# A change to a kernel

A Trainium2 kernel in Tile. Each change is traced through the code before it is run; then its result is given, and at the end why.

## The inputs

From the reference program:

~~~python
D_MODEL = 2048
BATCH = 1
SEQ = 256
DEPTH = 1
POOL_WIDTH = D_MODEL // 4
POOL_WINDOWS = (2, 4, 8, 16)
N_POOL_GROUPS = len(POOL_WINDOWS)
POOL_GROUP = POOL_WIDTH // N_POOL_GROUPS
RWKV_WIDTH = D_MODEL - POOL_WIDTH
HEAD_SIZE = 64
N_RWKV_HEADS = RWKV_WIDTH // HEAD_SIZE
DECAY_LORA = 64
AAA_LORA = 64
GATE_LORA = 224
RWKV_IN = 3 * RWKV_WIDTH + DECAY_LORA + AAA_LORA + GATE_LORA
IN_WIDTH = POOL_WIDTH + RWKV_IN
D_FF = 5632
MACARON_WEIGHT = 0.5
N_SUBLAYERS = 3
N_MOD = 3
NORM_EPS = 1e-6
LN_X_EPS = 1e-5 * HEAD_SIZE
kernel_name = 'hybrid_pool_rwkv7_macaron_block'
_drawn_inputs = setup_inputs
def setup_inputs(seed: int = 0) -> dict:
    key = jax.random.key(seed)
    ks = jax.random.split(key, 32)
    f32 = jnp.float32
    L, D = DEPTH, D_MODEL
    def nrm(k, shape, scale):
        return jax.random.normal(k, shape, f32) * scale
    return {
        'x': nrm(ks[0], (BATCH, SEQ, D), 1.0),
        'c': nrm(ks[1], (BATCH, D), 1.0),
        'w_ada': nrm(ks[2], (L, D, N_SUBLAYERS * N_MOD * D), 0.1 * D ** -0.5),
        'b_ada': nrm(ks[3], (L, N_SUBLAYERS * N_MOD * D), 0.02),
        'norm_pre': 1.0 + nrm(ks[4], (L, N_SUBLAYERS, D), 0.05),
        'norm_post': 1.0 + nrm(ks[5], (L, N_SUBLAYERS, D), 0.05),
        'ffn1_w_gate': nrm(ks[6], (L, D, D_FF), D ** -0.5),
        'ffn1_w_up': nrm(ks[7], (L, D, D_FF), D ** -0.5),
        'ffn1_w_down': nrm(ks[8], (L, D_FF, D), D_FF ** -0.5),
        'w_in': nrm(ks[9], (L, D, IN_WIDTH), D ** -0.5),
        'mu_shift': jax.random.uniform(ks[10], (L, RWKV_IN), f32, 0.0, 1.0),
        'pool_w': nrm(ks[11], (L, N_POOL_GROUPS, POOL_GROUP, POOL_GROUP), POOL_GROUP ** -0.5),
        'pool_scale': 1.0 + nrm(ks[12], (L, POOL_WIDTH), 0.1),
        'w0': jax.random.uniform(ks[13], (L, RWKV_WIDTH), f32, -6.0, 1.0),
        'w2': nrm(ks[14], (L, DECAY_LORA, RWKV_WIDTH), 0.1 * DECAY_LORA ** -0.5),
        'a0': nrm(ks[15], (L, RWKV_WIDTH), 0.1),
        'a2': nrm(ks[16], (L, AAA_LORA, RWKV_WIDTH), 0.5 * AAA_LORA ** -0.5),
        'g2': nrm(ks[17], (L, GATE_LORA, RWKV_WIDTH), GATE_LORA ** -0.5),
        'k_k': 0.85 + nrm(ks[18], (L, RWKV_WIDTH), 0.05),
        'k_a': 1.0 + nrm(ks[19], (L, RWKV_WIDTH), 0.05),
        'r_k': nrm(ks[20], (L, N_RWKV_HEADS, HEAD_SIZE), 0.1),
        'lnx_w': 1.0 + nrm(ks[21], (L, RWKV_WIDTH), 0.05),
        'lnx_b': nrm(ks[22], (L, RWKV_WIDTH), 0.02),
        'w_out': nrm(ks[23], (L, D, D), D ** -0.5),
        'ffn2_w_gate': nrm(ks[24], (L, D, D_FF), D ** -0.5),
        'ffn2_w_up': nrm(ks[25], (L, D, D_FF), D ** -0.5),
        'ffn2_w_down': nrm(ks[26], (L, D_FF, D), D_FF ** -0.5),
    }
def setup_inputs(seed=0):
    import zlib
    import numpy as np
    out = dict(_drawn_inputs(seed))
    spreads = {}
    factors = {'w2': 8.0, 'k_k': 2.977, 'lnx_b': 5.743}
    for name, (base, spread) in spreads.items():
        noise = np.random.default_rng([zlib.crc32(name.encode()), seed]).standard_normal(out[name].shape)
        drawn = base * np.exp(spread * noise) if base else spread * noise
        out[name] = jnp.asarray(drawn.astype(out[name].dtype))
    for name, factor in factors.items():
        out[name] = (out[name] * factor).astype(out[name].dtype)
    return out
~~~

## The kernel

This version passes the check below. Parts that the changes do not touch are left out, as marked.

~~~python
from contextlib import ExitStack
import numpy as np
import concourse.bacc as bacc
import concourse.bass as bass
import concourse.tile as tile
from concourse import mybir
from concourse.bass_utils import run_bass_kernel_spmd
F32 = mybir.dt.float32
F32R = mybir.dt.float32r
AF = mybir.ActivationFunctionType
ALU = mybir.AluOpType
PSUM = bass.MemoryType.PSUM
P = 128
T = 256
D = 2048
KD = D // P
DFF = 5632
EPS = 1e-6
LN_EPS = 1e-5 * 64
FF_GROUPS = (12, 12, 12, 8)
FF_OUTER = 6
# ... lines 22 to 28 left out
NC = T // C
B = 8
LEVEL0 = B.bit_length() - 1
LOG_DECAY = -float(np.exp(-0.5))
CONST_LAYOUT = (("ident", P), ("blocks", P), ("center", C), ("tri", P), ("gmask", P),
                ("lmask", 6 * C), ("eye", C), ("recip", 4 * 16),
                ("same", P), ("bmask", C // B), ("imask", B))
def constant_pack():
# ... lines 37 to 40 left out
    for i in range(6):
        s = 1 << i
        levels.append((q == j) | ((q // (2 * s) == j // (2 * s)) & (q % (2 * s) >= s) & (j % (2 * s) < s)))
    recip = np.concatenate([1.0 / np.minimum(np.arange(1, 17), w) for w in POOL_WINDOWS])
    parts = {
        "ident": p == f,
# ... lines 47 to 51 left out
        "eye": q == j,
        "recip": np.broadcast_to(recip, (P, 64)),
        "same": p // B == f // B,
        "bmask": q // B == np.arange(C // B)[None, :],
        "imask": q % B == np.arange(B)[None, :],
    }
    return np.ascontiguousarray(np.concatenate([parts[k].astype(np.float32) for k, _ in CONST_LAYOUT], 1))
class Block:
    def __init__(self, ctx, tc, I, out):
        self.ctx, self.tc, self.nc, self.I, self.out = ctx, tc, tc.nc, I, out
        pool = lambda name, bufs, **kw: ctx.enter_context(tc.tile_pool(name=name, bufs=bufs, **kw))
# ... lines 63 to 68 stand in the diff
        return f"{s}_{self.uid}"
    def tile(self, pool, shape, dt=F32, tag=None, **kw):
        return pool.tile(shape, dt, tag=tag, name=self.name(tag), **kw)
    def constants(self):
        nc, const = self.nc, self.const
        width = sum(w for _, w in CONST_LAYOUT)
        ct = self.tile(const, [P, width], tag="consts")
        nc.sync.dma_start(ct, self.I["consts"])
        at = 0
        for key, w in CONST_LAYOUT:
            setattr(self, key, ct[:, at:at + w])
            at += w
        self.ones = self.tile(const, [P, P], tag="ones")
        nc.vector.memset(self.ones, 1.0)
        self.eps = self.tile(const, [P, 1], tag="eps")
        nc.vector.memset(self.eps, EPS)
        self.ln_eps = self.tile(const, [P, 1], tag="ln_eps")
        nc.vector.memset(self.ln_eps, LN_EPS)
    def load_columns(self, groups):
# ... lines 88 to 90 left out
        for key, ap in groups:
            n = ap.shape[0] // P
            off = 0
            while off < n:
                take = min(n - off, P - used)
                cur.append((key, ap, off, take, used))
                used += take
                off += take
                if used == P:
                    sets.append((cur, used))
                    cur, used = [], 0
        if cur:
            sets.append((cur, used))
        with self.tc.tile_pool(name="psc", bufs=2, space=PSUM) as psc, \
                self.tc.tile_pool(name="stage", bufs=2) as stage:
            for si, (items, used) in enumerate(sets):
                st = self.tile(stage, [P, P], tag="stage")
                for key, ap, off, take, at in items:
                    nc.sync.dma_start(st[at:at + take, :],
                                      ap[off * P:(off + take) * P].rearrange("(n p) -> n p", p=P))
                ps = self.tile(psc, [P, P], tag="psc")
                nc.tensor.transpose(ps[:, :used], st[:used, :], self.ident[:used, :used])
                ct = self.tile(self.const, [P, P], tag=f"cols{si}")
                nc.vector.tensor_copy(ct[:, :used], ps[:, :used])
                for key, ap, off, take, at in items:
                    self.col.setdefault(key, []).append((off, take, ct, at))
                if any(it[0] == "a0" for it in items):
                    ng = self.tile(self.const, [P, P], tag=f"ng{si}")
                    nc.vector.tensor_scalar(ng[:, :used], ct[:, :used], -1.0, None, ALU.mult)
                    for key, ap, off, take, at in items:
# ... lines 121 to 127 left out
        for off, take, ct, at in self.col[key]:
# ... lines 129 to 132 left out
        for off, take, ct, at in self.col[key]:
# ... lines 134 to 136 left out
    def load(self, w, kt0, nkt, c0, nc_, tag="raw", bufs=None):
        raw = self.tile(self.raws, [P, nkt, nc_], tag=tag, **({"bufs": bufs} if bufs else {}))
        self.nc.sync.dma_start(
            raw, w[kt0 * P:(kt0 + nkt) * P, c0:c0 + nc_].rearrange("(k p) c -> p k c", p=P))
        return raw
    def split(self, raw):
        nc = self.nc
        shape = list(raw.shape)
        hi = self.tile(self.split_pool, shape, F32R, tag="hi")
        lo = self.tile(self.split_pool, shape, F32R, tag="lo")
        with self.tc.high_priority():
            nc.scalar.copy(hi, raw)
            nc.vector.tensor_tensor(lo, raw, hi.bitcast(F32), ALU.subtract)
        return hi, lo
    def mm3(self, ps, hi, lo, x, start, stop):
        nc = self.nc
        nc.tensor.matmul(ps, hi, x[:, 0, :], start=start, stop=False)
        nc.tensor.matmul(ps, hi, x[:, 1, :], start=False, stop=False)
        nc.tensor.matmul(ps, lo, x[:, 0, :], start=False, stop=stop)
# ... lines 156 to 160 left out
    def ada_step(self, psum):
# ... lines 162 to 166 left out
        if k4 == 0:
            self.acc = [self.tile(self.accs, [P, 512], tag="acc") for _ in cols]
        for half in range(2):
            raws = [self.load(self.I["w_ada"], 4 * k4 + 2 * half, 2, v * D + q * 512, 512, "ada", self.ada_bufs)
                    for v, q in cols]
            for i in range(2):
                k = 4 * k4 + 2 * half + i
                ck = self.csilu[:, k:k + 1]
                for raw, acc in zip(raws, self.acc):
                    if k == 0:
                        nc.vector.tensor_scalar(acc, raw[:, i, :], ck, None, ALU.mult)
                    else:
                        nc.vector.scalar_tensor_tensor(acc, raw[:, i, :], ck, acc, ALU.mult, ALU.add)
        if k4 == 3:
            for (v, q), acc in zip(cols, self.acc):
                ps = self.tile(psum, [P, 512], tag="mm")
                for j in range(4):
                    nc.tensor.transpose(ps[:, j * P:(j + 1) * P], acc[:, j * P:(j + 1) * P], self.ident)
                m = self.mod[:, v, 4 * q:4 * q + 4]
                nc.vector.tensor_reduce(m, ps.rearrange("p (j t) -> p j t", j=4), mybir.AxisListType.X, ALU.add)
                for a, n_, ap in self.columns("b_ada", v * KD + 4 * q, 4):
                    nc.vector.tensor_tensor(m[:, a:a + n_], m[:, a:a + n_], ap, ALU.add)
# ... lines 189 to 199 left out
    def ln_exp(self, *args, **kw):
        a = self.nc.scalar.activation(*args, **kw)
        self.tc.add_manual_dep(
            a.ins, self.table.ins.name,
            mybir.DependencyInfo(mybir.DependencyClass.NoSync, mybir.DependencyReason.DATA),
            reason="activation table")
        return a
    def rsqrt(self, out, x, v, tmp, scale, bias):
        nc = self.nc
        if x is not None:
            nc.vector.tensor_scalar(v, x, scale, bias, ALU.mult, ALU.add)
        self.ln_exp(out, v, AF.Ln)
        self.ln_exp(out, out, AF.Exp, scale=-0.5)
# ... lines 213 to 218 stand in the diff
        nc.vector.tensor_tensor(block[:, 0, :], block[:, 0, :], block[:, 1, :], ALU.add)
        nc.tensor.matmul(ps, self.ones, block[:, 0, :], start=first, stop=last)
# ... lines 221 to 227 stand in the diff
        for q in range(4):
            sq = self.work()
            self.nc.scalar.activation(sq, self.xT[:, 4 * q:4 * q + 4, :], AF.Square)
            self.sums(ps, sq, q == 0, q == 3)
# ... lines 232 to 238 stand in the diff
            nc.vector.scalar_tensor_tensor(gs[:, a:a + n], self.mod[:, 3 * s + 1, 4 * q + a:4 * q + a + n], 1.0, ap,
                                           ALU.add, ALU.mult)
# ... lines 241 to 253 stand in the diff
        for a, n, ap in self.columns("norm_post", s * KD, KD):
            nc.vector.scalar_tensor_tensor(g[:, a:a + n], self.mod[:, 3 * s + 2, a:a + n], 1.0, ap,
                                           ALU.add, ALU.mult)
# ... lines 257 to 287 stand in the diff
            nc.vector.tensor_tensor(t, r, szz, ALU.mult)
            nc.vector.scalar_tensor_tensor(t, sxz, 2.0, t, ALU.mult, ALU.add)
# ... lines 290 to 300 stand in the diff
            block(q)
            for i, (w, c0, n, outs, parts) in enumerate(loads):
                raw = self.load(w, 4 * q, 4, c0, n)
                tick(q, i)
                nk = min(4, piece // n)
                if parts is not None:
                    banks = [outs() for _ in range(n // (2 * P))]
                    row = [(i * P, banks[i // 2][:, i % 2, :], i % 2 == 0, i % 2 == 1) for i in range(n // P)]
                else:
                    row = outs
                for pc in range(0, 4, nk):
                    hi, lo = self.split(raw[:, pc:pc + nk, :])
                    for off, ps, first, last in row:
                        for k in range(nk):
                            kt = 4 * q + pc + k
                            cs = slice(off, off + P)
                            start, stop = (pc + k == 0, pc + k == 3) if parts is not None else (kt == 0, kt == KD - 1)
                            self.mm3(ps, hi[:, k, cs], lo[:, k, cs], self.hT[:, kt], first and start, last and stop)
                if parts is not None:
                    for i, ps in enumerate(banks):
                        part = parts[:, 2 * i:2 * i + 2, :]
                        if q == 0:
                            nc.scalar.copy(part, ps)
                        else:
                            nc.vector.tensor_tensor(part, part, ps, ALU.add)
    def ffn(self, wg, wu, wd, every, mm, actp, block, outer_tick, spill, post_begin):
        nc = self.nc
        chunk = 0
        def tick(more=True):
            nonlocal chunk
            chunk += 1
            if more and chunk % every == 0:
                self.ada_step(mm)
        def act(gate, up):
            nonlocal last
            s = self.tile(actp, [P, T], tag="silu", bufs=2)
            last = nc.scalar.activation(s, gate, AF.Silu)
            nc.vector.tensor_tensor(s, s, up, ALU.mult)
            a = self.tile(actp, [P, 2, T], F32R, tag="act")
            nc.scalar.copy(a[:, 0, :], s)
            nc.vector.tensor_tensor(a[:, 1, :], s, a[:, 0, :].bitcast(F32), ALU.subtract)
            acts.append(a)
        last = None
        acts = []
        pss = [[self.tile(mm, [P, 2, T], tag="mm") for _ in range(FF_OUTER // 2)] for _ in range(2)]
        pick = lambda which, f: pss[which][f // 2][:, f % 2, :]
        loads = []
        for f in range(0, FF_OUTER, 4):
            for which, w in enumerate((wg, wu)):
                n = min(4, FF_OUTER - f)
                loads.append((w, f * P, n * P, [(i * P, pick(which, f + i), i % 2 == 0, i % 2 == 1)
                                                for i in range(n)], None))
        for f in range(0, spill, 2):
            for which, w in enumerate((wg, wu)):
                part = 2 * f + 2 * which
                loads.append((w, (FF_OUTER + f) * P, 2 * P, lambda: self.tile(mm, [P, 2, T], tag="mm"),
                              self.yT[:, part:part + 2, :]))
        self.outer(loads, block, outer_tick, 1024)
        for f in range(FF_OUTER):
            act(pick(0, f), pick(1, f))
        for f in range(spill):
            at = 2 * (f - f % 2) + f % 2
            act(self.yT[:, at, :], self.yT[:, at + 2, :])
        f0 = 0
        for gi, n in enumerate(FF_GROUPS):
            for f in range(f0 if gi else FF_OUTER + spill, f0 + n, 2):
                pss = []
                for w in (wg, wu):
                    ps = [self.tile(mm, [P, 2, T], tag="mm")[:, 0, :] for _ in range(2)]
                    pss.append(ps)
                    for kc in range(2):
                        raw = self.load(w, 8 * kc, 8, f * P, 2 * P)
                        tick()
                        for pc in range(2):
                            hi, lo = self.split(raw[:, 4 * pc:4 * pc + 4, :])
                            for c in range(2):
                                for k in range(4):
                                    kt = 8 * kc + 4 * pc + k
                                    cs = slice(c * P, (c + 1) * P)
                                    self.mm3(ps[c], hi[:, k, cs], lo[:, k, cs], self.hT[:, kt],
# ... lines 381 to 410 stand in the diff
        nc = self.nc
        with self.tc.tile_pool(name="psx", bufs=4, space=PSUM) as psx:
            for tt in range(2):
                raw = self.load(self.I["x"], tt, 1, 0, D)[:, 0, :]
                for q in range(4):
                    ps = self.tile(psx, [P, 512], tag="psx")
                    for j in range(4):
                        nc.tensor.transpose(ps[:, j * P:(j + 1) * P], raw[:, (4 * q + j) * P:(4 * q + j + 1) * P],
# ... lines 419 to 457 stand in the diff
            self.ada_step(self.mm)
    def mixer(self, ctx):
        nc, tc, I = self.nc, self.tc, self.I
        pool = lambda name, bufs, **kw: ctx.enter_context(tc.tile_pool(name=name, bufs=bufs, **kw))
        self.chunks = 0
        self.mm = pool("mmx", 2, space=PSUM)
        self.pa = pool("pa", 1, space=PSUM)
        self.w1 = pool("w1", 1)
        self.w2p = pool("w2p", 2)
        self.work = lambda: self.tile(self.w2p, [P, 4, T], tag="G", bufs=3)
        w_in = I["w_in"]
        lora0 = POOL_WIDTH + 3 * R
        xw = self.tile(self.w1, [C + 1, T], tag="xw")
        xa = self.tile(self.w1, [P, T], tag="xa")
        xg = self.tile(self.w1, [P, 2, T], tag="xg")
        nc.vector.memset(xw[C:C + 1, :], 1.0)
        last = []
        def lora(i, ps):
            if i == 0:
                self.shift(xa, ps, "mu_shift", 36)
                last.append(nc.scalar.activation(xw[:C, :], xa[:C, :], AF.Tanh))
            else:
                key, j = (("mu_shift", 37), ("mu_tail", 0))[i - 1]
                t = self.tile(self.small, [P, T], tag="t1", bufs=4)
                self.shift(t, ps, key, j)
                last.append(nc.scalar.activation(xg[:, i - 1, :], t, AF.Sigmoid))
        state, rkv = {}, {}
        def take(which, j, ps):
            t = self.tile(self.w2p, [P, T], tag="rkv"[which], bufs=4)
            self.shift(t, ps, "mu_shift", which * NP + j)
            rkv[j, which] = t
        def stage(n):
            if n - 2 in state:
                self.rwkv_b(n - 2, state[n - 2])
            if n - 1 in state:
                self.rwkv_m(n - 1, state[n - 1])
        bank = lambda tag: self.tile(self.pa, [P, 2, T], tag=tag)
        banks = [bank(t) for t in ("sa", "ga", "pb", "zb", "sb")]
        loads = [(w_in, lora0, 352, [(0, banks[0][:, 0, :], True, False), (P, banks[0][:, 1, :], False, True),
                                     (352 - P, banks[1][:, 0, :], True, True)], None)]
# ... lines 498 to 504 stand in the diff
        self.xw, self.xa, self.xg = xw, xa, xg
        for i in range(2):
            for which in range(3):
                take(which, i, banks[2 + which][:, i, :])
        for g in range(NP // 2):
            lw = self.load_lora(g)
            if g:
                for which in range(3):
                    self.dense(w_in, POOL_WIDTH + which * R + g * 2 * P, 2, self.hT,
                               lambda i, ps: take(which, 2 * g + i, ps))
            for i in range(2):
                j = 2 * g + i
                stage(j)
                state[j] = self.rwkv_a(j, *(rkv[j, w] for w in range(3)), lw, i)
        stage(NP)
        stage(NP + 1)
        for h in range(2):
            self.dense(w_in, h * 2 * P, 2, self.hT, lambda i, ps: self.pool_branch(2 * h + i, ps))
        for k in range(KD):
            y = self.yT[:, k, :]
            nc.scalar.copy(self.hT[:, k, 0, :], y)
# ... lines 526 to 536 stand in the diff
        PAD = 16
        pw = self.tile(self.w2p, [P, P], tag="pool_w", bufs=1)
        nc.sync.dma_start(pw, self.I["pool_w"][i])
        work = self.tile(self.w2p, [P, 2, NC, P], tag="G", bufs=3).rearrange("p a c t -> p (a c t)")
        u, *s = [work[:, n * (PAD + T):(n + 1) * (PAD + T)] for n in range(3)]
        for t in [u] + s:
            nc.vector.memset(t[:, :PAD], 0.0)
        nc.scalar.copy(u[:, PAD:], ps)
        cur, step = u, 1
        while step < win:
            nxt = s[0] if cur is not s[0] else s[1]
            nc.vector.tensor_tensor(nxt[:, PAD:], cur[:, PAD:], cur[:, PAD - step:PAD + T - step], ALU.add)
            cur, step = nxt, 2 * step
        pooled = s[0] if cur is not s[0] else s[1]
        head, rest = slice(PAD, PAD + 16), slice(PAD + 16, PAD + T)
        nc.vector.scalar_tensor_tensor(pooled[:, rest], cur[:, rest], 1.0 / win, u[:, rest], ALU.mult, ALU.subtract)
        nc.vector.tensor_tensor(pooled[:, head], cur[:, head], self.recip[:, i * 16:(i + 1) * 16], ALU.mult)
# ... lines 554 to 556 left out
        nc.scalar.activation(self.yT[:, i, :], po, AF.Copy, scale=self.column("pool_scale", i))
    def load_lora(self, g):
        nc, I = self.nc, self.I
        cs = slice(g * 2 * P, (g + 1) * 2 * P)
        w2 = self.tile(self.w2p, [C + 1, 2 * P], tag="lw2")
        a2 = self.tile(self.w2p, [P, 2 * P], tag="la2")
        g2 = self.tile(self.w2p, [P, 2, 2 * P], tag="lg2")
        nc.sync.dma_start(w2[:C, :], I["w2"][:, cs])
        nc.sync.dma_start(w2[C:C + 1, :], I["w0"][cs].rearrange("(n p) -> n p", n=1))
        nc.sync.dma_start(a2[C:, :], I["a2"][:, cs])
        nc.sync.dma_start(g2[:, 0, :], I["g2"][:P, cs])
        nc.vector.memset(g2[:32, 1, :], 0.0)
        nc.sync.dma_start(g2[32:, 1, :], I["g2"][P:, cs])
        return w2, a2, g2
    def rwkv_a(self, j, r, k, v, lw, i):
        nc = self.nc
        w2, a2, g2 = lw
        cs = slice(i * P, (i + 1) * P)
        hs = (slice(0, C), slice(C, P))
        t1 = lambda: self.tile(self.small, [P, T], tag="t1", bufs=4)
# ... lines 577 to 579 left out
        ps = sa()
        for tt in range(2):
            nc.tensor.matmul(ps[:, tt * P:(tt + 1) * P], self.xw[:, tt * P:(tt + 1) * P], w2[:, cs],
                             start=True, stop=True)
        nc.tensor.matmul(ps[:, T:], a2[C:, cs], self.xa[C:, :], start=True, stop=True)
        e = self.tile(self.w2p, [P, 2 * T], tag="sig", bufs=1)
        self.ln_exp(e[:, :T], ps[:, :T], AF.Exp, scale=-1.0)
        self.ln_exp(e[:, T:], ps[:, T:], AF.Exp, scale=-1.0, bias=self.column("-a0", j))
        self.ln_exp(e, e, AF.Ln, bias=1.0)
        self.ln_exp(e, e, AF.Exp, scale=-1.0)
# ... lines 590 to 592 left out
        nc.scalar.activation(sq, k, AF.Square, scale=k_k)
        ps = sa()
        L, ns = ps[:, :T], ps[:, T:]
        for tt in range(2):
# ... lines 597 to 602 left out
        self.ln_exp(Wi, L, AF.Exp, scale=-1.0)
# ... lines 604 to 609 left out
        nc.scalar.activation(kp, a, AF.Identity, bias=self.column("1-k_a", j), scale=self.column("k_a", j))
# ... lines 611 to 620 left out
        G = self.tile(self.w2p, [P, 2, NC, P], tag="G", bufs=3)
# ... lines 622 to 634 left out
        ps = sa()[:, :T]
        nc.tensor.matmul(ps, self.blocks, rk, start=True, stop=True)
# ... lines 637 to 639 left out
    def rwkv_m(self, j, st):
# ... lines 641 to 645 left out
        zb = lambda: self.tile(self.pa, [P, 512], tag="zb")
# ... lines 647 to 657 left out
        ps = pb()[:, :NC * B * B]
        nc.tensor.matmul(ps, self.same, dg.rearrange("p c s t -> p (c s t)"), start=True, stop=True)
        ps = ps.rearrange("p (c s t) -> p c s t", c=NC, s=B)
        x = self.tile(self.w1, [P, NC, B], tag="x")
        nc.vector.tensor_copy(x, self.imask.unsqueeze(1).broadcast_to([P, NC, B]))
        for s_ in range(B - 1):
            n = B - 1 - s_
            tmp = self.tile(self.w1, [P, NC, B], tag="xt")
# ... lines 666 to 670 left out
        ps = ch(pb()[:, :T])
# ... lines 672 to 695 left out
        ps = pb()[:, :NC * H].rearrange("p (c t) -> p c t", c=NC)
# ... lines 697 to 701 left out
        ps = zb()[:, :NC * H].rearrange("p (c t) -> p c t", c=NC)
# ... lines 703 to 708 left out
        ps = ch(pb()[:, :T])
# ... lines 710 to 720 left out
        ps = zb().rearrange("p (c t) -> p c t", c=NC)
# ... lines 722 to 725 left out
    def rwkv_b(self, j, st):
# ... lines 727 to 729 left out
        sb = lambda n: self.tile(self.pa, [P, 512], tag="sb")[:, :n]
        t2 = lambda: self.tile(self.w2p, [P, T], tag="t2", bufs=3)
        yp = self.tile(self.pa, [P, 512], tag="y")[:, :T]
        for c in range(NC):
# ... lines 734 to 739 left out
            ps = sb(C)
            for h in range(2):
                nc.tensor.matmul(ps[hs[h]], X[hs[h], c], rh[hs[h]], start=True, stop=True)
            nc.scalar.copy(SV[hs[0], c, 0, :], ps[hs[0]])
            nc.vector.tensor_copy(SV[hs[1], c, 1, :], ps[hs[1]])
            if c < NC - 1:
                ps = sb(C)
                for h in range(2):
                    nc.tensor.matmul(ps[hs[h]], bt[:, c, hs[h]], SV[:, c, h, :], start=True, stop=True)
                for h in range(2):
                    if c == 0:
                        nc.scalar.copy(S0[hs[h], 1, h, :], ps[hs[h]])
                    else:
                        nc.vector.scalar_tensor_tensor(S0[hs[h], c + 1, h, :], S0[hs[h], c, h, :],
                                                       W[hs[h], c, :], ps[hs[h]], ALU.mult, ALU.add)
            ts = slice(c * C, (c + 1) * C)
# ... lines 756 to 760 left out
        nc.scalar.activation(sq, yp, AF.Square)
        ps = sb(T)
        nc.tensor.matmul(ps, self.blocks, sq, start=True, stop=True)
        var, inv = t2(), t2()
        self.rsqrt(inv, ps, var, sq, 1.0 / C, LN_EPS)
        nc.vector.scalar_tensor_tensor(inv, yp, self.column("lnx_w", j), inv, ALU.mult, ALU.mult)
        nc.vector.scalar_tensor_tensor(inv, inv, self.column("lnx_b", j), st["bv"], ALU.add, ALU.add)
        ps = sb(T)
        for kt in range(2):
            nc.tensor.matmul(ps, st["g2"][:, kt, st["cs"]], self.xg[:, kt, :], start=kt == 0, stop=kt == 1)
        nc.vector.tensor_tensor(self.yT[:, 4 + j, :], inv, ps, ALU.mult)
    def vectors(self):
        I = self.I
        return [("norm_pre", I["norm_pre"]), ("norm_post", I["norm_post"]), ("c", I["c"]),
                ("pool_scale", I["pool_scale"]), ("k_k", I["k_k"]),
                ("b_ada", I["b_ada"]), ("a0", I["a0"]), ("k_a", I["k_a"]), ("r_k", I["r_k"]),
                ("lnx_w", I["lnx_w"]), ("lnx_b", I["lnx_b"]), ("mu_shift", I["mu_shift"][:38 * P]),
                ("mu_tail", I["mu_shift"][RWKV_IN - P:])]
    def begin(self):
        nc = self.nc
        self.xT = self.tile(self.big, [P, KD, T], tag="xT")
        self.yT = self.tile(self.big, [P, KD, T], tag="yT")
        self.hT = self.tile(self.big, [P, KD, 2, T], F32R, tag="hT")
        self.load_columns(self.vectors())
        self.csilu = self.tile(self.const, [P, KD], tag="csilu")
        for a, n, ap in self.columns("c", 0, KD):
            self.use_ln_exp([nc.scalar.activation(self.csilu[:, a:a + n], ap, AF.Silu)])
        self.load_x()
    def phase(self, ctx, raws, split, ada_bufs):
        tc = self.tc
# ... lines 791 to 803 stand in the diff
            actp = ph.enter_context(tc.tile_pool(name="act1", bufs=15))
            self.pre_begin(mm)
            def block(q):
                while self.ada_pos < 4 * (q + 1):
                    self.ada_step(mm)
                self.pre_block(0, q)
            def outer_tick(q, i):
                if i % 2 == 0 and q < 3:
                    self.ada_step(mm)
            self.ffn(I["ffn1_w_gate"], I["ffn1_w_up"], I["ffn1_w_down"], 3, mm, actp, block, outer_tick, FF_SPILL,
                     lambda banks: (self.ada_finish(5, mm), self.post_begin(0, 0.5, banks)))
            self.post_end(True)
        with ExitStack() as ph:
            self.phase(ph, 2, 4, 2)
# ... lines 818 to 831 stand in the diff
FLAT = {"c", "b_ada", "norm_pre", "norm_post", "mu_shift", "pool_scale", "w0", "a0", "k_k", "k_a", "r_k",
        "lnx_w", "lnx_b"}
def host_layout(inputs):
    arrays = {}
    for n in NAMES:
        a = np.asarray(inputs[n])[0]
        arrays[n] = np.ascontiguousarray(a.reshape(-1) if n in FLAT else a)
    arrays["consts"] = constant_pack()
    return arrays
def kernel(**inputs):
    arrays = host_layout(inputs)
    nc = bacc.Bacc("TRN2", target_bir_lowering=False, num_devices=1)
    I = {n: nc.dram_tensor(f"in_{n}_dram", a.shape, F32, kind="ExternalInput").ap() for n, a in arrays.items()}
    out = nc.dram_tensor("out_0_dram", (T, D), F32, kind="ExternalOutput").ap()
    with tile.TileContext(nc) as tc, ExitStack() as ctx:
        Block(ctx, tc, I, out).run()
    r = run_bass_kernel_spmd(nc, [{f"in_{n}_dram": a for n, a in arrays.items()}], core_ids=[0])
    return np.asarray(r.results[0]["out_0_dram"]).reshape(1, T, D)
~~~

## The check

Each version is built for the chip and then run in the instruction-level simulator with its race detector on. The run must end, and the outputs must be finite and agree with the reference within bounds. A version can fail by a data race, a semaphore race, a deadlock, NaN or inf, wrong values, a read of memory that it has not written, or a refusal by the build. The simulator fills memory that was never written with NaN and refuses most reads of bytes that still belong to an earlier tile. Tile gives a tile its slot at its first write; tiles of one tag take their slots in the order in which the code first writes them, while other ready work may be reordered; a deadlock over slots is found when the kernel is built. The race detector takes semaphore waits and drains, with what follows from them, as order. Queue order serves between TensorE's matmuls and transposes, except in the row-tile case below; on another engine it does not order a compute instruction's write after an earlier compute instruction's read, whatever the distance. It also counts as data races, when nothing orders them, two engines on one PSUM bank and 32-partition quadrant, reads included; two matmuls from different row tiles of one tiling mode into one bank and quadrant; and two Pool instructions in which different Q7 cores both read or both write the same 16 partitions, the cores being counted from each operand's start partition. A wait on an engine's compute instruction covers its earlier compute instructions. Most reads of SBUF or PSUM bytes last written under another tensor's name are refused, padding included.

## Change 1, to the kernel above

~~~diff
--- before.py
+++ after.py
@@ -63,6 +63,7 @@
         self.const = pool("const", 1)
         self.big = pool("big", 1)
         self.accs = pool("accs", 2)
+        self.small = pool("small", 2)
         self.uid = 0
     def name(self, s):
         self.uid += 1
@@ -213,6 +214,14 @@
         nc.scalar.activation(tmp, out, AF.Square)
         nc.vector.scalar_tensor_tensor(tmp, v, -0.5, tmp, ALU.mult, ALU.mult)
         nc.vector.scalar_tensor_tensor(out, tmp, 1.5, out, ALU.add, ALU.mult)
+    def rsqrt_now(self, out, x, v, tmp, scale, bias):
+        nc = self.nc
+        self.ln_exp(out, x, AF.Ln, scale=scale, bias=bias)
+        nc.vector.tensor_scalar(v, x, -0.5 * scale, -0.5 * EPS, ALU.mult, ALU.add)
+        self.ln_exp(out, out, AF.Exp, scale=-0.5)
+        nc.vector.tensor_tensor(tmp, v, out, ALU.mult)
+        nc.vector.tensor_tensor(tmp, tmp, out, ALU.mult)
+        nc.vector.scalar_tensor_tensor(out, tmp, 1.5, out, ALU.add, ALU.mult)
     def sums(self, ps, block, first, last):
         nc = self.nc
         nc.vector.tensor_tensor(block[:, :2, :], block[:, :2, :], block[:, 2:, :], ALU.add)
@@ -221,7 +230,7 @@
     def rstd(self, ss, key):
         r = self.tile(self.const, [P, T], tag=key)
         v, tmp = (self.tile(self.small, [P, T], tag="t1", bufs=4) for _ in range(2))
-        self.rsqrt(r, ss, v, tmp, 1.0 / D, EPS)
+        self.rsqrt_now(r, ss, v, tmp, 1.0 / D, self.eps)
         return r
     def pre_begin(self, psum):
         ps = self.tile(psum, [P, 512], tag="mm")[:, :T]
@@ -232,7 +241,7 @@
         self.sxx = self.tile(self.const, [P, T], tag="sxx")
         self.nc.scalar.copy(self.sxx, ps)
         self.pre_r = self.rstd(self.sxx, "rpre")
-    def pre_block(self, s, q):
+    def pre_block(self, s, q, n=4):
         nc = self.nc
         gs = self.tile(self.small, [P, 4], tag="gs")
         for a, n, ap in self.columns("norm_pre", s * KD + 4 * q, 4):
@@ -241,13 +250,19 @@
         t = self.work()
         for i in range(4):
             nc.scalar.activation(t[:, i, :], self.xT[:, 4 * q + i, :], AF.Copy, scale=gs[:, i:i + 1])
-        nc.vector.tensor_tensor(t, t, self.pre_r.unsqueeze(1).broadcast_to([P, 4, T]), ALU.mult)
         for i in range(4):
+            if i % n == 0:
+                nc.vector.tensor_tensor(t[:, i:i + n, :], t[:, i:i + n, :],
+                                        self.pre_r.unsqueeze(1).broadcast_to([P, n, T]), ALU.mult)
             k = 4 * q + i
             sh = self.mod[:, 3 * s, k:k + 1]
             nc.scalar.activation(self.hT[:, k, 0, :], t[:, i, :], AF.Identity, bias=sh)
             nc.vector.scalar_tensor_tensor(self.hT[:, k, 1, :], t[:, i, :], sh, self.hT[:, k, 0, :].bitcast(F32),
                                            ALU.add, ALU.subtract)
+    def next_block(self, s, q):
+        n = 4 if q else 1
+        self.post_update(q, n)
+        self.pre_block(s, q, n)
     def post_begin(self, s, weight, banks):
         nc = self.nc
         g = self.tile(self.small, [P, KD], tag="gpost")
@@ -257,31 +272,51 @@
         if weight != 1.0:
             nc.vector.tensor_scalar(g, g, weight, None, ALU.mult)
         self.post_g, self.post_s = g, banks
+    def post_sums(self, tiles, first=False, last=False):
+        for ps, t in zip(self.post_s, tiles):
+            self.nc.tensor.matmul(ps, self.ones, t, start=first, stop=last)
     def post_block(self, q):
         nc = self.nc
-        n = 1 if q == 3 else 4
-        for k in range(4 * q, 4 * q + 4, n):
-            y, x = self.yT[:, k:k + n, :], self.xT[:, k:k + n, :]
-            first, last = k == 0, k == KD - n
-            for i in range(3):
-                if i == 1:
-                    for j in range(n):
-                        nc.scalar.activation(y[:, j, :], y[:, j, :], AF.Copy, scale=self.post_g[:, k + j:k + j + 1])
-                    if len(self.post_s) == 1:
-                        break
-                w = self.work()[:, :n, :]
-                if i == 1:
-                    nc.vector.tensor_tensor(w, x, y, ALU.mult)
-                else:
-                    nc.scalar.activation(w, y, AF.Square)
-                ps = self.post_s[i]
-                if n == 4:
-                    self.sums(ps, w, first, False)
-                else:
-                    nc.tensor.matmul(ps, self.ones, w[:, 0, :], start=False, stop=last)
+        qs = slice(4 * q, 4 * q + 4)
+        y, x = self.yT[:, qs, :], self.xT[:, qs, :]
+        tiles = []
+        for i in range(len(self.post_s)):
+            w = self.work()
+            if i == 1:
+                nc.vector.tensor_tensor(w, x, y, ALU.mult)
+            else:
+                nc.scalar.activation(w, y, AF.Square)
+            if i == 0:
+                for j in range(4):
+                    nc.scalar.activation(y[:, j, :], y[:, j, :], AF.Copy, scale=self.post_g[:, 4 * q + j:4 * q + j + 1])
+            t = self.tile(self.small, [P, T], tag="sum", bufs=9)
+            nc.vector.tensor_tensor(w[:, :2, :], w[:, :2, :], w[:, 2:, :], ALU.add)
+            nc.vector.tensor_tensor(t, w[:, 0, :], w[:, 1, :], ALU.add)
+            tiles.append(t)
+        return lambda: self.post_sums(tiles, first=q == 0)
+    def post_tile(self, k, y=None):
+        nc = self.nc
+        g = self.post_g[:, k:k + 1]
+        if y is None:
+            y = self.yT[:, k, :]
+        tiles = [self.tile(self.small, [P, T], tag="sum", bufs=9) for _ in self.post_s]
+        nc.scalar.activation(tiles[0], y, AF.Square)
+        if len(tiles) > 1:
+            nc.vector.scalar_tensor_tensor(tiles[1], y, g, self.xT[:, k, :], ALU.mult, ALU.mult)
+            nc.scalar.activation(tiles[2], y, AF.Square, scale=g)
+        nc.scalar.activation(self.yT[:, k, :], y, AF.Copy, scale=g)
+        return tiles
+    def post_last(self, pair, third, fourth):
+        for i, ps in enumerate(self.post_s):
+            for j, tiles in enumerate((pair, third, fourth)):
+                self.nc.tensor.matmul(ps, self.ones, tiles[i], start=False, stop=j == 2)
+    def post_pair(self, a, b):
+        for t, u in zip(a, b):
+            self.nc.vector.tensor_tensor(t, t, u, ALU.add)
+        return a
     def post_end(self, more):
         nc = self.nc
-        r = self.rstd(self.post_s[0], "rpost")
+        r = self.rpost = self.rstd(self.post_s[0], "rpost")
         if more:
             sxz, szz = self.post_s[1:]
             t = self.tile(self.small, [P, T], tag="t1", bufs=4)
@@ -290,11 +325,15 @@
             nc.vector.tensor_tensor(t, t, r, ALU.mult)
             nc.vector.tensor_tensor(self.sxx, self.sxx, t, ALU.add)
             self.pre_r = self.rstd(self.sxx, "rpre")
-        rb = r.unsqueeze(1).broadcast_to([P, 4, T])
-        for q in range(4):
-            qs = slice(4 * q, 4 * q + 4)
-            nc.vector.tensor_tensor(self.yT[:, qs, :], self.yT[:, qs, :], rb, ALU.mult)
-            nc.vector.tensor_tensor(self.xT[:, qs, :], self.xT[:, qs, :], self.yT[:, qs, :], ALU.add)
+    def post_update(self, q, n):
+        nc = self.nc
+        for op in (ALU.mult, ALU.add):
+            for k in range(4 * q, 4 * q + 4, n):
+                y, x = self.yT[:, k:k + n, :], self.xT[:, k:k + n, :]
+                if op == ALU.mult:
+                    nc.vector.tensor_tensor(y, y, self.rpost.unsqueeze(1).broadcast_to([P, n, T]), op)
+                else:
+                    nc.vector.tensor_tensor(x, x, y, op)
     def outer(self, loads, block, tick, piece):
         nc = self.nc
         for q in range(4):
@@ -381,30 +420,48 @@
                                              kt == 0, kt == KD - 1)
                 for c in range(2):
                     act(pss[0][c], pss[1][c])
-            if gi == len(FF_GROUPS) - 1:
+            final = gi == len(FF_GROUPS) - 1
+            pending = lambda: None
+            if final:
                 self.use_ln_exp([last])
                 post_begin([self.tile(mm, [P, 512], tag="mm")[:, :T] for _ in range(3)])
             for cb in range(4):
                 ps = [self.tile(mm, [P, 2, T], tag="mm")[:, 0, :] for _ in range(4)]
-                for kc in range(n // 4):
-                    raw = self.load(wd, f0 + 4 * kc, 4, cb * 512, 512)
-                    tick(gi < len(FF_GROUPS) - 1)
-                    for pc in range(2):
-                        hi, lo = self.split(raw[:, 2 * pc:2 * pc + 2, :])
-                        for c in range(4):
-                            for k in range(2):
-                                kt = 4 * kc + 2 * pc + k
-                                cs = slice(c * P, (c + 1) * P)
-                                self.mm3(ps[c], hi[:, k, cs], lo[:, k, cs], acts[kt],
-                                         kt == 0, kt == n - 1)
-                for c in range(4):
+                def take(c):
                     y = self.yT[:, 4 * cb + c, :]
                     if gi == 0:
                         nc.vector.tensor_copy(y, ps[c])
                     else:
                         nc.vector.tensor_tensor(y, y, ps[c], ALU.add)
-                if gi == len(FF_GROUPS) - 1:
-                    self.post_block(cb)
+                done = []
+                for kc in range(n // 4):
+                    raw = self.load(wd, f0 + 4 * kc, 4, cb * 512, 512)
+                    tick(not final)
+                    end = final and cb == 3 and kc == n // 4 - 1
+                    parts = [(pc, self.split(raw[:, 2 * pc:2 * pc + 2, :])) for pc in range(2)]
+                    for group in ([parts] * 4 if end else [[p] for p in parts]):
+                        for c in ([len(done)] if end else range(4)):
+                            for pc, (hi, lo) in group:
+                                for k in range(2):
+                                    kt = 4 * kc + 2 * pc + k
+                                    cs = slice(c * P, (c + 1) * P)
+                                    self.mm3(ps[c], hi[:, k, cs], lo[:, k, cs], acts[kt],
+                                             kt == 0, kt == n - 1)
+                        if end:
+                            take(c)
+                            done.append(self.post_tile(4 * cb + c))
+                            if c == 1:
+                                done[0] = self.post_pair(*done)
+                pending()
+                if not final:
+                    for c in range(4):
+                        take(c)
+                elif cb < 3:
+                    for c in range(4):
+                        take(c)
+                    pending = self.post_block(cb)
+                else:
+                    self.post_last(done[0], done[2], done[3])
             f0 += n
             acts = []
     def load_x(self):
@@ -419,39 +476,55 @@
                                             self.ident)
                     nc.vector.tensor_copy(self.xT[:, 4 * q:4 * q + 4, tt * P:(tt + 1) * P],
                                           ps.rearrange("p (j t) -> p j t", j=4))
-    def store_x(self):
-        nc = self.nc
-        with self.tc.tile_pool(name="psx2", bufs=4, space=PSUM) as psx:
-            outs = [self.tile(self.raws, [P, D], tag="raw") for _ in range(2)]
-            for q in range(4):
-                for tt in range(2):
-                    ps = self.tile(psx, [P, 512], tag="psx")
-                    for j in range(4):
-                        nc.tensor.transpose(ps[:, j * P:(j + 1) * P],
-                                            self.xT[:, 4 * q + j, tt * P:(tt + 1) * P], self.ident)
-                    o = outs[tt][:, q * 512:(q + 1) * 512]
-                    nc.scalar.copy(o, ps)
-                    nc.sync.dma_start(self.out[tt * P:(tt + 1) * P, q * 512:(q + 1) * 512], o)
+    def store_x(self, mm):
+        nc = self.nc
+        outs = [self.tile(self.raws, [P, D], tag="raw") for _ in range(2)]
+        for q in range(4):
+            self.post_update(q, 2)
+            for tt in range(2):
+                ps = self.tile(mm, [P, 512], tag="mm")
+                for j in range(4):
+                    nc.tensor.transpose(ps[:, j * P:(j + 1) * P],
+                                        self.xT[:, 4 * q + j, tt * P:(tt + 1) * P], self.ident)
+                o = outs[tt][:, q * 512:(q + 1) * 512]
+                nc.scalar.copy(o, ps)
+                nc.sync.dma_start(self.out[tt * P:(tt + 1) * P, q * 512:(q + 1) * 512], o)
     def shift(self, out, ps, key, i):
         nc = self.nc
         nc.scalar.activation(out, ps, AF.Copy, scale=self.column("1-" + key, i))
         nc.vector.scalar_tensor_tensor(out[:, 1:], ps[:, :T - 1], self.column(key, i), out[:, 1:],
                                        ALU.mult, ALU.add)
-    def dense(self, w, c0, n, x, cb):
-        ps = self.tile(self.mm, [P, 2, T], tag="mm")
+    def dense(self, w, c0, n, x, cb, banks=None):
+        if banks is None:
+            both = self.tile(self.mm, [P, 2, T], tag="mm")
+            ps = [both[:, c, :] for c in range(n)]
+        else:
+            ps = banks
         for kc in range(2):
             raw = self.load(w, 8 * kc, 8, c0, n * P)
             self.tick()
+            tail = []
             for pc in range(4):
-                hi, lo = self.split(raw[:, 2 * pc:2 * pc + 2, :])
+                parts = self.split(raw[:, 2 * pc:2 * pc + 2, :])
+                if banks is not None and kc == 1 and pc >= 2:
+                    tail.append((pc, parts))
+                    continue
                 for c in range(n):
-                    for k in range(2):
-                        kt = 8 * kc + 2 * pc + k
-                        cs = slice(c * P, (c + 1) * P)
-                        self.mm3(ps[:, c, :], hi[:, k, cs], lo[:, k, cs], x[:, kt], kt == 0 and c == 0,
-                                 kt == KD - 1 and c == n - 1)
-        for c in range(n):
-            cb(c, ps[:, c, :])
+                    self.dense_piece(ps, x, kc, pc, parts, c, banks is not None, n)
+            for c in range(n if tail else 0):
+                for pc, parts in tail:
+                    self.dense_piece(ps, x, kc, pc, parts, c, True, n)
+                cb(c, ps[c])
+        if banks is None:
+            for c in range(n):
+                cb(c, ps[c])
+    def dense_piece(self, ps, x, kc, pc, parts, c, own, n):
+        hi, lo = parts
+        for k in range(2):
+            kt = 8 * kc + 2 * pc + k
+            cs = slice(c * P, (c + 1) * P)
+            self.mm3(ps[c], hi[:, k, cs], lo[:, k, cs], x[:, kt], kt == 0 and (own or c == 0),
+                     kt == KD - 1 and (own or c == n - 1))
     def tick(self):
         self.chunks += 1
         if self.chunks % 4 == 0 and self.ada_pos < 8 * 8:
@@ -498,7 +571,7 @@
         for which in range(3):
             loads.append((w_in, POOL_WIDTH + which * R, 2 * P,
                           [(i * P, banks[2 + which][:, i, :], i == 0, i == 1) for i in range(2)], None))
-        self.outer(loads, lambda q: self.pre_block(1, q), lambda q, i: self.tick(), 512)
+        self.outer(loads, lambda q: self.next_block(1, q), lambda q, i: self.tick(), 512)
         for i in range(3):
             lora(i, banks[i // 2][:, i % 2, :])
         self.use_ln_exp(last)
@@ -526,11 +599,20 @@
             nc.vector.tensor_tensor(self.hT[:, k, 1, :], y, self.hT[:, k, 0, :].bitcast(F32), ALU.subtract)
         self.ada_finish(8, self.mm)
         self.post_begin(1, 1.0, [bank(t)[:, 0, :] for t in ("sa", "ga", "pb")])
-        for q in range(8):
+        pending = lambda: None
+        done = []
+        def tail(i, ps):
+            done.append(self.post_tile(KD - 2 + i, ps))
+        for q in range(7):
             self.dense(I["w_out"], q * 2 * P, 2, self.hT,
                        lambda i, ps: nc.scalar.copy(self.yT[:, 2 * q + i, :], ps))
+            pending()
+            pending = lambda: None
             if q % 2:
-                self.post_block(q // 2)
+                pending = self.post_block(q // 2)
+        pair = self.post_pair(*[self.post_tile(KD - 4 + i) for i in range(2)])
+        self.dense(I["w_out"], 7 * 2 * P, 2, self.hT, tail, [bank(t)[:, 0, :] for t in ("zb", "sb")])
+        self.post_last(pair, *done)
         self.post_end(True)
     def pool_branch(self, i, ps):
         nc, win = self.nc, POOL_WINDOWS[i]
@@ -791,13 +873,15 @@
         self.ada_bufs = ada_bufs
         self.raws = ctx.enter_context(tc.tile_pool(name=self.name("raws"), bufs=raws))
         self.split_pool = ctx.enter_context(tc.tile_pool(name=self.name("split"), bufs=split))
-        self.small = ctx.enter_context(tc.tile_pool(name=self.name("small"), bufs=2))
-        self.work = lambda: self.tile(self.small, [P, 4, T], tag="work", bufs=2)
+    def work_pool(self, ctx):
+        pool = ctx.enter_context(self.tc.tile_pool(name=self.name("work"), bufs=2))
+        self.work = lambda: self.tile(pool, [P, 4, T], tag="work")
     def run(self):
         I, tc = self.I, self.tc
         self.constants()
         with ExitStack() as ph:
             self.phase(ph, 4, 4, 4)
+            self.work_pool(ph)
             self.begin()
             self.ada_begin((1, 0, 2, 4, 3, 5, 7, 6, 8))
             mm = ph.enter_context(tc.tile_pool(name="mm1", bufs=8, space=PSUM))
@@ -818,14 +902,13 @@
             self.mixer(ph)
         with ExitStack() as ph:
             self.phase(ph, 4, 4, 4)
+            self.work_pool(ph)
             mm = ph.enter_context(tc.tile_pool(name="mm2", bufs=8, space=PSUM))
             actp = ph.enter_context(tc.tile_pool(name="act2", bufs=15))
-            self.ffn(I["ffn2_w_gate"], I["ffn2_w_up"], I["ffn2_w_down"], 12, mm, actp, lambda q: self.pre_block(2, q), lambda q, i: None, 0,
+            self.ffn(I["ffn2_w_gate"], I["ffn2_w_up"], I["ffn2_w_down"], 12, mm, actp, lambda q: self.next_block(2, q), lambda q, i: None, 0,
                      lambda banks: (self.ada_finish(9, mm), self.post_begin(2, 0.5, banks[:1])))
             self.post_end(False)
-        with ExitStack() as ph:
-            self.phase(ph, 4, 4, 4)
-            self.store_x()
+            self.store_x(mm)
 NAMES = ("x", "c", "w_ada", "b_ada", "norm_pre", "norm_post", "ffn1_w_gate", "ffn1_w_up", "ffn1_w_down",
          "w_in", "mu_shift", "pool_w", "pool_scale", "w0", "w2", "a0", "a2", "g2", "k_k", "k_a", "r_k",
          "lnx_w", "lnx_b", "w_out", "ffn2_w_gate", "ffn2_w_up", "ffn2_w_down")
~~~

### Trace

1. The hunks in order.
- `__init__`: pool `small` (bufs 2) opens once for the whole kernel.
- `rsqrt_now`/`rstd`: Ln straight from `x` with `bias=self.eps`; tiles `v`, `tmp` of tag `t1`.
- `pre_block(s, q, n=4)`: multiply by `pre_r` in pieces of `n`. `next_block` runs `post_update`, then `pre_block`.
- `post_sums`, `post_block`, `post_tile`, `post_last`, `post_pair`: new tag `sum`, `[P, T]`, `bufs=9`, in `small`; matmuls with `ones` into `post_s` are deferred.
- `post_end`/`post_update`: the residual update moves into the next phase; `self.rpost` is kept.
- `ffn`: the last down chunk is regrouped per column, with deferred `pending`.
- `store_x(mm)`: uses the phase's `mm` PSUM tag.
- `dense`/`dense_piece`: optional own banks. `mixer`: `next_block`, and a split tail on `zb` and `sb`.
- `phase`/`work_pool`/`run`: `work` moves to its own pool (2 bufs) in both FFN phases; `store_x` moves inside the second.

2. `rsqrt_now`. The Ln takes `x` with `scale=1.0/D` and bias `self.eps`, a `[P, 1]` tile memset in `constants`. `v` is -0.5·x/D - 0.5·EPS, which is -0.5(x/D + EPS). Then `out` = y, `tmp` = v·y², and the result is (v·y² + 1.5)·y, a Newton step. ScalarE and VectorE may both read `x` in PSUM, and each instruction has one PSUM tensor. Two engines on one bank would collide without order, but Tile serializes same-bank pairs within a tensor. This closes.

3. `pre_block`: does the loop `for a, n, ap in self.columns("norm_pre", s * KD + 4 * q, 4)` overwrite the new argument `n`? Yes. `vectors()` puts norm_pre first with 6144/128 = 48 columns, all in the first set of 128, so the request for 4 columns lies in one piece. The printed use `gs[:, a:a + n]` makes `n` the piece's width, so `n` ends as 4. At i = 0 the multiply covers `t[:, 0:4, :]`; at i = 1, 2, 3 nothing is done. The values are right; only the intended finer split for q = 0 is lost.

4. Moved update. Phase 1's `post_end(True)` writes `rpost` and `rpre` in `const` while the `post_s` banks are still held. The mixer's `next_block(1, q)` then reads `yT`, `rpost` and `xT`. Does anything overwrite `yT` first? The mixer's loads pass `None` for `parts`, and `rwkv_b` writes `yT[:, 4 + j, :]` after `outer`. In FFN2 the spill is 0, so `yT` is first rewritten by `take` at gi = 0, after `outer`. `rpost` is next allocated by the following `post_end`, after all four blocks. This closes.

5. `ffn`'s last group, n = 8: `kc` is 0 and 1. At cb = 3, kc = 1, `end` holds, `[parts] * 4` gives four passes, and `[len(done)]` gives c = 0, 1, 2, 3. Each column sees kt 4 to 7 once, so stop falls on kt = 7. `pending` of q = 0 has start=True, q = 1 and 2 do not, and `post_last` stops at j == 2. The pair, third and fourth make 4 columns, so all 16 columns enter the sums.

6. `sum` slots at cb = 3. The deferred q = 2 tiles hold 3, `done[0]` 3 and `done[1]` 3, which is 9. The adds of `post_pair` free `done[1]`'s three for c = 2. Column c = 3 needs three more, and those held by q = 2 are freed by `pending()`, written later. Its matmuls depend only on tiles already written and on `post_s`, so they are ready work that can be placed ahead. No certain cycle shows here.

7. Mixer tail. `dense` for q = 7 gets two separate banks, so `own` gives each its own start at kt = 0 and stop at kt = 15; `tail` pieces pc = 2, 3 of kc = 1 finish before `cb`. `post_tile(KD - 2 + i, ps)` reads a PSUM `y` with an SBUF `xT`, one PSUM tensor. `post_tile(KD - 4 + i)` covers 12 and 13, which q = 6 copied into `yT`. All 16 columns are covered.

8. `store_x(mm)` uses `[P, 512]` fp32, one bank, in `mm2`'s 8 slots. `post_update(q, 2)` precedes each q's transposes. The final `post_s` is one bank, read before. This closes.

9. SBUF space in the FFN phases: `sum` adds 9 slots of 256·4 = 1024 bytes, 9216 bytes per partition. Does anything shrink? `work` was 2 × 4096 in `small` and is 2 × 4096 in its own pool; `act1`, `raws` and `split` are unchanged. In the first phase these are open together (printed tiles only):
- `big`: xT 16384, yT 16384, hT 16·2·256·4 = 32768; 65536.
- `const`: consts of width 1232 with C = 64 (128+128+64+128+128+384+64+64+128+8+8), 4928; ones 512; three column sets 1536 (371 columns); csilu 64; sxx, rpre, rpost 3072; 10112. The value of C is in left-out lines, but `DECAY_LORA` = 64 rows go into `w2[:C, :]`.
- `accs`: 2 × 2048 = 4096.
- `raws`: tag raw 4·512·4 = 8192 × 4 = 32768; tag ada 2·512·4 = 4096 × 4 = 16384.
- `split`: hi and lo, each 2·512·4 = 4096 × 4; 32768.
- `act1`: act 2048 × 15 = 30720; silu 2 × 1024 = 2048; 32768.
- `work`: 8192.
- `small`: t1 4096, sum 9216, gs 32, gpost 128; 13472.

10. Running total: 65536 + 10112 = 75648; + 4096 = 79744; + 49152 = 128896; + 32768 = 161664; + 32768 = 194432; + 8192 = 202624; + 13472 = 216096 bytes. The Trainium skill's page on SBUF gives 224 KiB per partition, about 208 KiB usable after the 16 KiB descriptor scratch: about 212,800 bytes. The total is over by about 3,300 bytes.

11. Can the sum be too high? Every line is a printed shape times a printed count, and the left-out tiles (`mod`, the `ng` and `1-` columns, eps) only add. Without `sum` it is 206880, which fits with about 5,900 bytes to spare, in keeping with the passing kernel; the growth of 9216 exceeds that. `small` is now open from the start to the end, so its `sum` slots stand beside `act1` in any case, and the tag is used in that phase by `post_block`. The 16 KiB scratch is the one premise: with all 224 KiB usable the pools would fit.

12. Forecast: the arithmetic, the moved update and the bank use close, and the slot order shows no certain cycle. The nine `sum` slots push phase 1 past the usable SBUF, and this is met while the kernel is built, before any simulation. The expected result is a refusal for lack of space.

Verdict before the run: the build refuses it (chance of passing: 14 in 100).

### Result

The version was refused by the build.

~~~text
ValueError: Not enough space for pool "act1" with 32 kb per partition, max_allocated=0 in MemoryType.SB. There was 27.15625 kb per partition left
  Pool allocated at kernel.py:888
  line 929, in kernel: with tile.TileContext(nc) as tc, ExitStack() as ctx:
~~~

## Trying a fix

Steps 9 to 11 found this fault. The message's pool "act1" is their 15 `act` and 2 `silu` slots, 32 KiB, with 27.15625 KiB left: 4960 bytes short, where the printed tiles alone gave about 3,300. Twelve `act` slots, one full group, ask 26 KiB. "act2" stands beside like pools and needs the same cut.

~~~diff
--- before.py
+++ after.py
@@ -886,5 +886,5 @@
             self.ada_begin((1, 0, 2, 4, 3, 5, 7, 6, 8))
             mm = ph.enter_context(tc.tile_pool(name="mm1", bufs=8, space=PSUM))
-            actp = ph.enter_context(tc.tile_pool(name="act1", bufs=15))
+            actp = ph.enter_context(tc.tile_pool(name="act1", bufs=12))
             self.pre_begin(mm)
             def block(q):
@@ -905,5 +905,5 @@
             self.work_pool(ph)
             mm = ph.enter_context(tc.tile_pool(name="mm2", bufs=8, space=PSUM))
-            actp = ph.enter_context(tc.tile_pool(name="act2", bufs=15))
+            actp = ph.enter_context(tc.tile_pool(name="act2", bufs=12))
             self.ffn(I["ffn2_w_gate"], I["ffn2_w_up"], I["ffn2_w_down"], 12, mm, actp, lambda q: self.next_block(2, q), lambda q, i: None, 0,
                      lambda banks: (self.ada_finish(9, mm), self.post_begin(2, 0.5, banks[:1])))
~~~

The cut frees 6144 bytes against 4960 missing, so 1184 remain. A group holds at most 12 `act` tiles, and the next group's wait only for down matmuls written earlier, so no cycle arises. The chief risk is the mixer: `small` adds the same 9216 bytes of `sum` beside `w1` and `w2p`, whose left-out tiles cannot be counted, and may overflow. The tight `sum` order at the last column is a smaller risk. Chance of passing: 66 in 100.

The patched version was refused by the build.

~~~text
ValueError: Not enough space for pool "w2p" with 79.125 kb per partition, max_allocated=0 in MemoryType.SB. There was 70.78125 kb per partition left
  Pool allocated at kernel.py:534
  line 929, in kernel: with tile.TileContext(nc) as tc, ExitStack() as ctx:
~~~

### A second try, on top of the first

The first fault is gone: "act1" now fits. The growth of `small` also overfilled the mixer, which the first refusal hid. The message asks 79.125 KiB for "w2p" with 70.78125 KiB left, 8.34375 KiB or 8544 bytes short. `small` spans all phases, so its nine `sum` tiles of 1024 bytes stand there, 9216 bytes; without them 672 bytes remain. In the mixer they are first written only after the last `rwkv_b`, when the tags "r", "k" and "v" of `w2p` are done with: 12 slots of the same `[P, T]` shape. A repair has to take `sum` out of `small`: the FFN phases keep nine slots in their `work` pool, and the mixer's tile i takes the tag `"rkv"[i]`. This leaves the splits, weight buffers and deferred sums as they are.

~~~diff
--- before.py
+++ after.py
@@ -290,5 +290,5 @@
                 for j in range(4):
                     nc.scalar.activation(y[:, j, :], y[:, j, :], AF.Copy, scale=self.post_g[:, 4 * q + j:4 * q + j + 1])
-            t = self.tile(self.small, [P, T], tag="sum", bufs=9)
+            t = self.sum_tile(i)
             nc.vector.tensor_tensor(w[:, :2, :], w[:, :2, :], w[:, 2:, :], ALU.add)
             nc.vector.tensor_tensor(t, w[:, 0, :], w[:, 1, :], ALU.add)
@@ -300,5 +300,5 @@
         if y is None:
             y = self.yT[:, k, :]
-        tiles = [self.tile(self.small, [P, T], tag="sum", bufs=9) for _ in self.post_s]
+        tiles = [self.sum_tile(i) for i in range(len(self.post_s))]
         nc.scalar.activation(tiles[0], y, AF.Square)
         if len(tiles) > 1:
@@ -539,4 +539,5 @@
         self.w2p = pool("w2p", 2)
         self.work = lambda: self.tile(self.w2p, [P, 4, T], tag="G", bufs=3)
+        self.sum_tile = lambda i: self.tile(self.w2p, [P, T], tag="rkv"[i], bufs=4)
         w_in = I["w_in"]
         lora0 = POOL_WIDTH + 3 * R
@@ -877,4 +878,5 @@
         pool = ctx.enter_context(self.tc.tile_pool(name=self.name("work"), bufs=2))
         self.work = lambda: self.tile(pool, [P, 4, T], tag="work")
+        self.sum_tile = lambda i: self.tile(pool, [P, T], tag="sum", bufs=9)
     def run(self):
         I, tc = self.I, self.tc
~~~

The mixer gains 9216 bytes against 8544 missing, and "w2p" does not grow. Each of its three tags holds at most three sums at the tail, within four slots. The FFN totals stay the same, with 1184 bytes spare in phase 1. What remains open is behind the build's space check: the slot order of `sum` at the last FFN column, where column 3 waits for the deferred matmuls, and the numbers, which no run has yet reached. Chance of passing: 77 in 100.

The patched version passed the check.

The run confirms space and values together, in the simulator and not on a chip. The patch cures the fault but gives up three `act` slots per FFN phase, so fewer tiles can be written ahead. That "act2" needs the cut was not tested alone. The second try's "has to take `sum` out of `small`" is too strict: making 8544 bytes of room in other pools open in the mixer would also meet the space check. One part of the change stays lost: `for a, n, ap in` in `pre_block` still overwrites its argument `n`; renaming the loop's name would mend it.

## Why change 1 failed

Every pool open at one time must fit in the partition together, and each phase has its own total. The rule comes from the messages, and the limit from the Trainium skill's page on SBUF. A tag's slots count for as long as its pool is open, whether or not the phase is writing them at that moment.

The messages show two phases that break it, for one reason: `tag="sum", bufs=9` adds 9216 bytes to `small`. Before the change `post_block` made no `sum` tiles and summed inside its `work` tiles. That left 9216 - 4960 = 4256 bytes spare in the first phase and 9216 - 8544 = 672 in the mixer. In the printed lines the move of `small` to `__init__` adds nothing here, since `phase` opened that pool in each phase before and the two FFN phases and the mixer each use its tags `t1`, `gs` and `gpost`. A tag that only one phase uses would now count in all, and the left-out lines could hold one; the spare room above assumes that they do not. `work` kept its two slots in the FFN phases, so nothing offset the new tag.

The build stops at the first pool that does not fit, so the mixer's shortage showed only once `act1` was cut.

On a chip. The build refuses this version, so no program exists and nothing reaches a chip.

The trace in hindsight. The forecast of a refusal was right, and steps 9 to 11 decided it for the first phase. The trace did not total the mixer, where the same growth left too little room.

Recounted, the trace has 216096 - 32768 = 183328 bytes standing before `act1`. With the limit of about 212,800 bytes, the message implies about 212,800 - 27808, some 185,000. The roughly 1,700 bytes between are likely tiles that step 9 did not count (`mod`, the `ng` and `1-` columns, `eps`, `ln_eps`) and padding. Step 9 called its list "printed tiles only", but `eps`, `ln_eps` and the `ng` tile are printed too and are missing from it; step 11 rightly said that such tiles "only add", but counted `ng` and eps as left out. This fits the 16 KiB scratch premise that step 11 left open.

The value of C rested on left-out lines. The patched version passed with nine `sum` slots in the FFN phases, so step 6's order ended without a deadlock there, with twelve `act` slots. Its outputs bear out steps 2 to 8 as far as the check reaches.

To carry over. When a change adds a tag, slots or larger tiles to a pool, sum in bytes every pool open beside it in each phase that the pool spans, and compare the growth with the spare room against the roughly 208 KiB usable per partition.
